# A change to a kernel

A Trainium2 kernel in raw Bass. Each change is traced through the code before it is run; then its result is given, and at the end why.

## The inputs

From the reference program:

~~~python
D_MODEL = 1024
BATCH = 1
SEQ = 1024
DEPTH = 1
DEC_BATCH = 1
DEC_SEQ = 64
PAST_LEN = 128
CHUNK = 64
HEAD_DIM = 64
MIX_WIDTH = D_MODEL
W_A = MIX_WIDTH // 2
W_B = MIX_WIDTH - W_A
H_A = W_A // HEAD_DIM
H_B = W_B // HEAD_DIM
N_PREV_CHUNKS = 8
BAND_CHUNKS = N_PREV_CHUNKS + 1
BAND_PAST = N_PREV_CHUNKS * CHUNK
REL_CLIP = 128
N_REL = 2 * REL_CLIP + 1
Q_BLOCK = 128
N_GROUPS = 4
EXPERTS_PER_GROUP = 8
N_EXPERTS = N_GROUPS * EXPERTS_PER_GROUP
TOP_K_IN_GROUP = 2
D_EXPERT = D_MODEL // 4
IN_COLS = 3 * W_A + H_A + 3 * W_B
SPLITS = (W_A, 2 * W_A, 3 * W_A, 3 * W_A + H_A, 3 * W_A + H_A + W_B, 3 * W_A + H_A + 2 * W_B)
N_MOD = 6
RMS_EPS = 1e-6
ATTN_SCALE = HEAD_DIM ** -0.5
FORGET_BIAS_INIT = 3.0
kernel_name = 'hymba_fox_chunkband_hmoe_stream_step'
~~~

The reference program's inputs, by name, type and shape:

~~~text
x_prompt: float32 [1, 1024, 1024]
x_sample: float32 [1, 64, 1024]
cache_k_a: float32 [1, 1, 128, 8, 64]
cache_v_a: float32 [1, 1, 128, 8, 64]
cache_logf_a: float32 [1, 1, 128, 8]
cache_k_b: float32 [1, 1, 128, 8, 64]
cache_v_b: float32 [1, 1, 128, 8, 64]
c_prompt: float32 [1, 1024]
c_sample: float32 [1, 1024]
w_ada: float32 [1, 1024, 6144]
b_ada: float32 [1, 6144]
norm_mix: float32 [1, 1024]
norm_ffn: float32 [1, 1024]
w_in: float32 [1, 1024, 3080]
b_fgate: float32 [1, 8]
rel_bias: float32 [1, 8, 257]
onorm_a: float32 [1, 512]
onorm_b: float32 [1, 512]
w_out: float32 [1, 1024, 1024]
w_router_group: float32 [1, 1024, 4]
b_router_group: float32 [1, 4]
w_router_expert: float32 [1, 1024, 32]
b_router_expert: float32 [1, 32]
w_gate: float32 [1, 32, 1024, 256]
w_up: float32 [1, 32, 1024, 256]
w_down: float32 [1, 32, 256, 1024]
norm_final: float32 [1024]
~~~

## The kernel

This version passes the check below. Parts that the changes do not touch are left out, as marked.

~~~python
from contextlib import ExitStack
import concourse.bass as bass
from concourse import mybir
F32 = mybir.dt.float32
F32R = mybir.dt.float32r
I32 = mybir.dt.int32
ALU = mybir.AluOpType
ACT = mybir.ActivationFunctionType
AX = mybir.AxisListType
P = 128
D = 1024
NC = D // P
SEQ, DEC, PAST = 1024, 64, 128
NT = SEQ // P
TOK = SEQ + DEC
HD = 64
# ... lines 17 to 19 left out
BAND_TILES = 5
BAND = BAND_TILES * P
NG, EPG, NE = 4, 8, 32
NR = NG + NE
DE = 256
# ... lines 25 to 37 stand in the diff
FAR = 1 << 20
BIG = 1e38
V_C, V_BADA, V_NMIX, V_ONORM, V_NFFN, V_END = 0, 16, 64, 72, 80, 88
K_ID, K_ONES = 0, P
K_PRIG = 2 * P
K_PRIE = K_PRIG + NG
# ... lines 44 to 50 stand in the diff
HALVES = 12
GROUP = 32
HELD = 4
# ... lines 54 to 57 left out
def alone(eng, sem, value, waited):
    eng.wait_ge(sem, value)
    eng.sem_inc(waited, 1)
def ahead(i, j, m):
    return (j + m) % 2, i + (j + m) // 2
def rep(ap, dim, n):
    a = ap.unsqueeze(dim)
    shape = list(a.shape)
    shape[dim] = n
    return a.to_broadcast(shape)
class Scope:
    def __init__(self, nc, ctx, name):
        self.nc, self.ctx, self.name = nc, ctx, name
        self.sems = []
    def sb(self, name, shape, dt=F32):
        return self.ctx.enter_context(self.nc.sbuf_tensor(f"{self.name}_{name}_sb", shape, dt))
    def ps(self, name, shape, dt=F32):
        return self.ctx.enter_context(self.nc.psum_tensor(f"{self.name}_{name}_ps", shape, dt))
    def sem(self, name):
        self.sems.append(self.ctx.enter_context(self.nc.semaphore(f"{self.name}_{name}_sem")))
        return self.sems[-1]
class Own:
    def __init__(self, eng, sem, base=0):
        self.eng, self.sem, self.base, self.n = eng, sem, base, 0
    def __call__(self, ins, wait=True):
        ins.then_inc(self.sem, 1)
        self.n += 1
        if wait:
            self.eng.wait_ge(self.sem, self.base + self.n)
def build(nc, a, o):
    with ExitStack() as ctx:
        keep = Scope(nc, ctx, "keep")
        consts = keep.sb("consts", [P, K_END])
        vecs = keep.sb("vecs", [P, V_END])
        mod = keep.sb("mod", [P, 6, NC, 2])
        rows_all = keep.sb("rows_all", [P, NT + 1, D])
        waited = keep.sem("waited")
        k = dict(
            waited=waited,
            consts=consts, vecs=vecs, mod=mod, rows_all=rows_all,
            forget=nc.dram_tensor("forget_bias", (8, KEYS), F32, kind="Internal").ap(),
            h2=nc.dram_tensor("h2_rows", (TOK, D), F32, kind="Internal").ap(),
            lists=nc.dram_tensor("lists", (LISTS, 4), I32, kind="Internal").ap(),
            yrows=nc.dram_tensor("expert_rows", (2 * TOK, D), F32, kind="Internal").ap(),
        )
        with ExitStack() as attention:
            hT = [attention.enter_context(nc.sbuf_tensor(f"hT_{n}", [P, NC, TOK], F32R)) for n in ("hi", "lo")]
            with ExitStack() as c:
                s = Scope(nc, c, "in")
                modulate_in(nc, s, a, o, k, hT)
                k["past"] = s.sems
            w_scope = Scope(nc, attention, "w_qkv")
            w = dict(raw=w_scope.sb("raw", [P, NC // 2, 3 * P]), hi=w_scope.sb("hi", [P, NC, 3 * P], F32R),
                     lo=w_scope.sb("lo", [P, NC, 3 * P], F32R))
            k["w_ld"], k["w_split"] = w_scope.sem("ld"), w_scope.sem("split")
            for group in ("fox", "band"):
                with ExitStack() as c:
# ... lines 115 to 121 stand in the diff
                experts(nc, Scope(nc, c2, "moe"), a, k)
            with ExitStack() as c2:
                finish(nc, Scope(nc, c2, "fin"), a, o, k, g2)
def modulation_rows(pe, w, sc, out):
    parts = P // GROUP
    for kc in range(NC):
        first = GROUP * (kc % parts)
        ins = pe.matmul(out[first:first + GROUP, :], sc[:, kc, :], w[:, kc, :], start=(kc < parts), stop=(kc >= NC - parts))
    return ins
def modulate_in(nc, s, a, o, k, hT):
    consts, vecs, mod = k["consts"], k["vecs"], k["mod"]
# ... lines 133 to 141 left out
    half = s.sb("minus_half", [P, 1])
# ... lines 143 to 153 left out
    xT_ps = [s.ps(f"xT{j}", [P, NC, P]) for j in range(2)]
    mod_ps = s.ps("mod", [P, 512])
# ... lines 156 to 164 left out
    xT_ready, xT_out_act, xT_out_dve = s.sem("xT_ready"), s.sem("xT_out_act"), s.sem("xT_out_dve")
# ... lines 166 to 169 left out
    own_dve, own_act = s.sem("own_dve"), s.sem("own_act")
# ... lines 171 to 195 left out
    def _(pool):
# ... lines 197 to 204 left out
        def lower(t, j):
            r = rows_of(t)
            pool.wait_ge(hi_done, t + 1)
            cols = bass.ds(t * P, r)
# ... lines 209 to 215 left out
    def _(act):
# ... lines 217 to 220 left out
        def load(t, j):
# ... lines 222 to 226 left out
        own = Own(act, own_act)
# ... lines 228 to 265 left out
    def _(pe):
        pe.wait_ge(silu_done, 1)
        ident = consts[:, K_ID:K_ID + P]
# ... lines 269 to 319 left out
    def _(dve):
        own = Own(dve, own_dve)
# ... lines 322 to 363 left out
        one = consts[0:8, K_ONES:K_ONES + 1]
# ... lines 365 to 371 left out
def unit_keys(group, t):
    if t == NT:
        return [(SEQ, PAST, "cache"), (SEQ + PAST, DEC, NT)]
    first = max(0, t - BAND_TILES + 1) if group == "band" else 0
    return [(b * P, P, b) for b in range(first, t + 1)]
def attend(nc, s, group, a, o, k, hT, w):
    fox = group == "fox"
    consts, rows_all, waited = k["consts"], k["rows_all"], k["waited"]
    g = 0 if fox else 1
    ident = consts[:, K_ID:K_ID + P]
# ... lines 382 to 405 left out
    slot = [t % 4 for t in range(NT)] + [1]
# ... lines 407 to 413 left out
        s.sem(n) for n in ("pT_ready", "pT_out", "o_ready", "oT_out", "back_ready", "rden_done", "o_out"))
# ... lines 415 to 492 left out
    def _(pe):
        with pe.Fori(0, PAIRS) as i:
            def rows(t):
# ... lines 496 to 498 left out
                last = max((v for v in range(t) if slot[v] == slot[t]), default=None)
# ... lines 500 to 541 left out
            def transpose(u):
                (t, h), kb = units[u], keys[u]
                r = rows_of(t)
                alone(pe, exp_done, UNITS * i + u + 1, waited)
                for b0, b1 in chunks[u]:
                    for b in range(b0, b1):
                        m = kb[b][1]
                        ins = pe.transpose(pT_ps[0:m, b, 0:r], probs[u % 2][0:r, b * P:b * P + m], ident[0:r, 0:r])
                    ins.then_inc(pT_ready, 1)
# ... lines 551 to 592 left out
    def _(dve):
# ... lines 594 to 598 left out
        with dve.Fori(0, PAIRS) as i:
# ... lines 600 to 604 left out
            def lower(t):
# ... lines 606 to 609 left out
                if t < TILES:
                    low = q_both[HD:P, :, t * P:t * P + r]
# ... lines 612 to 658 left out
    def _(act):
# ... lines 660 to 667 left out
        with act.Fori(0, PAIRS) as i:
# ... lines 669 to 675 left out
            def upper(t):
# ... lines 677 to 682 left out
                act.activation(k_hi[:, :, k0:k0 + r], bank[:, 2:4, :], ACT.Copy).then_inc(hi_done, 1)
            def exp(u):
                r, n = rows_of(units[u][0]), sum(b[1] for b in keys[u])
                act.wait_ge(max_done, UNITS * i + u + 1)
                act.activation(probs[u % 2][0:r, 0:n], probs[u % 2][0:r, 0:n], ACT.Exp, bias=nmax[0:r, u:u + 1],
                               scale=-1.0, accum_out=denom[0:r, u:u + 1]).then_inc(exp_done, 1)
            def columns_out(at):
                r = rows_of(ORDER[at])
                act.wait_ge(o_ready, TILES * i + at + 1)
                act.activation(oT[:, 0:r], o_ps[at % 2][:, 0:r], ACT.Copy).then_inc(oT_out, 1)
            def rows_out(at):
                t = ORDER[at]
                r = rows_of(t)
                act.wait_ge(back_ready, TILES * i + at + 1)
                act.wait_ge(rden_done, UNITS * i + 2 * at + 2)
                for h in range(2):
                    ins = act.activation(rows_all[0:r, t, bass.ds(i * P + (512 * g + HD * h), HD)],
                                         o_ps[at % 2][0:r, P + HD * h:P + HD * h + HD], ACT.Copy,
                                         scale=rden[0:r, 2 * at + h:2 * at + h + 1])
# ... lines 702 to 710 left out
            for u in range(UNITS):
# ... lines 712 to 715 left out
                elif u % 2 == 0 and u >= 2:
                    columns_out(u // 2 - 1)
# ... lines 718 to 724 stand in the diff
    w_out = s.sb("w_out", [P, NC, D])
    w_r = s.sb("w_r", [P, NC, NR])
    b_r = s.sb("b_r", [P, NR])
    earlier = s.sb("earlier", [P, P])
    g1, sh2, a2 = (s.sb(n, [P, 2, D]) for n in ("gate1_rows", "shift2_rows", "scale2_rows"))
    a2col = s.sb("a2col", [P, NC, 2])
    half = s.sb("minus_half", [P, 2 * NG * 2])
    x = s.sb("x", [P, D])
# ... lines 733 to 739 left out
    h2 = s.sb("h2", [P, D])
# ... lines 741 to 754 left out
    oh = s.sb("oh", [P, 2, NE])
    dv, ev, den = s.sb("dv", [P, 1]), s.sb("ev", [P, 1]), s.sb("den", [P, 1])
    picked = s.sb("picked", [P, NE])
    before = s.sb("before", [P, NE])
    slot = s.sb("slot", [P, NE])
    junk = s.sb("junk", [P, NE])
    slot_f = s.sb("slot_f", [P, 2])
# ... lines 762 to 773 stand in the diff
    ld, gate_cols, gate_ready, gate_out = s.sem("ld"), s.sem("gate_cols"), s.sem("gate_ready"), s.sem("gate_out")
    half_set, scaled, zeroed = s.sem("half_set"), s.sem("scaled"), s.sem("zeroed")
    osq_done, hms_done, hr_done, on_ready = s.sem("osq_done"), s.sem("hms_done"), s.sem("hr_done"), s.sem("on_ready")
    oT_ready, oT_out, y_ready, y_used = s.sem("oT_ready"), s.sem("oT_out"), s.sem("y_ready"), s.sem("y_used")
    x_ld, x1_done, xsq_done, ms_done, rstd_done = (s.sem(n) for n in ("x_ld", "x1_done", "xsq_done", "ms_done", "rstd_done"))
    scaled_h2, h2_ready, h2_stored = s.sem("scaled_h2"), s.sem("h2_ready"), s.sem("h2_stored")
# ... lines 780 to 786 stand in the diff
    GATES = [(G1, g1), (SH2, sh2), (SC2, a2), (G2, g2)]
    LOOP = range(0, NT - 3)
    def over_steps(eng, step):
        for n in range(-3, 0):
            step(n)
        with eng.Fori(LOOP.start, LOOP.stop) as n:
# ... lines 793 to 800 left out
    def _(sp):
        sp.dma_start(w_out[:, :, :], a["w_out"]).then_inc(ld, 16)
        sp.dma_start(w_r[:, :, :], a["w_r"]).then_inc(ld, 16)
        sp.dma_start(b_r[:, :], rep(a["b_r"], 0, P)).then_inc(ld, 16)
        sp.dma_start(earlier[:, :], a["consts"][:, K_BEFORE:K_BEFORE + P]).then_inc(ld, 16)
        def step(n):
            t = n + 1
            if live(t):
                r = rows_of(t)
                sp.wait_ge(x1_done, t)
                sp.dma_start(x[0:r, :], xs if r == DEC else xp[bass.ds(t * P, P), :]).then_inc(x_ld, 16)
            if live(n):
                r = rows_of(n)
                sp.wait_ge(h2_ready, n + 1)
                sp.dma_start(k["h2"][bass.ds(n * P, r), :], h2[0:r, :]).then_inc(h2_stored, 16)
        over_steps(sp, step)
        sp.wait_ge(h2_stored, 16 * (NT + 1))
    @block.gpsimd
    def _(pool):
# ... lines 820 to 825 stand in the diff
                t, r = n + 1, rows_of(n + 1)
                pool.wait_ge(x_ld, 16 * (t + 1))
                pool.wait_ge(y_used, t + 1)
                pool.tensor_tensor(tile_rows(t, r), y[0:r, :], x[0:r, :], ALU.add).then_inc(x1_done, 1)
            if live(n + 3):
                t, r = n + 3, rows_of(n + 3)
                pool.wait_ge(hms_done, t + 1)
                pool.tensor_tensor(hr[0:r, :], hs[0:r, :], half[0:r, :], ALU.pow).then_inc(hr_done, 1)
            if live(n + 1):
                t, r = n + 1, rows_of(n + 1)
                pool.wait_ge(ms_done, t + 1)
                pool.tensor_tensor(rstd[0:r, :], ms[0:r, :], half[0:r, 0:1], ALU.pow).then_inc(rstd_done, 1)
                pool.wait_ge(scaled_h2, t + 1)
                pool.tensor_tensor(h2[0:r, :], h2[0:r, :], sh2[0:r, cond_of(t), :], ALU.add).then_inc(h2_ready, 1)
            if live(n):
                r = rows_of(n)
                alone(pool, slots_done, n + 1, waited)
                for pick in range(2):
                    pool.indirect_dma_start(k["lists"], bass.IndirectOffsetOnAxis(ap=slot_i[0:r, pick:pick + 1], axis=0),
                                            entry[0:r, pick, :], None, bounds_check=LISTS - 1, oob_is_err=False)\
# ... lines 846 to 851 stand in the diff
        for n, (sec, _) in enumerate(GATES):
            for cond in range(2):
# ... lines 854 to 857 left out
                for c in range(NC):
                    col = a2col[:, c, cond:cond + 1] if sec == SC2 else mod[:, sec, c, cond:cond + 1]
# ... lines 860 to 885 left out
        def route(t):
# ... lines 887 to 892 left out
        def positions(t):
# ... lines 894 to 897 left out
            pe.matmul(pos_ps[0:r, 0:NE], ones[:, 0:r], before[:, :], start=False, stop=True).then_inc(pos_ready, 1)
        def step(n):
# ... lines 900 to 903 left out
            if live(n):
                route(n)
# ... lines 906 to 908 left out
                positions(n)
        over_steps(pe, step)
# ... lines 911 to 921 stand in the diff
            _, dst = GATES[m // 2]
            src = (oT_ps, h2T_ps)[m % 2]
            act.wait_ge(gate_ready, m + 1)
            act.activation(dst[:, m % 2, :], src[:, :, :].rearrange("p c n -> p (c n)"), ACT.Copy).then_inc(gate_out, 1)
        def step(n):
            if live(n):
                r = rows_of(n)
                act.wait_ge(h2T_ready, n + 1)
                act.activation(h2T[:, :, 0:r], h2T_ps[:, :, 0:r], ACT.Copy).then_inc(h2T_out, 1)
            if live(n + 2):
                r = rows_of(n + 2)
                act.wait_ge(oT_ready, n + 3)
                act.activation(oT[:, :, 0:r], oT_ps[:, :, 0:r], ACT.Copy).then_inc(oT_out, 1)
# ... lines 935 to 951 left out
    def _(dve):
# ... lines 953 to 958 left out
        dve.tensor_copy(tok[:, :, :], consts[:, K_TOK:K_TOK + 4].rearrange("p (a b) -> p a b", a=2)).then_inc(w_own, 1)
# ... lines 960 to 963 left out
        def gated(t):
# ... lines 965 to 967 left out
            dve.tensor_tensor(y[0:r, :], y_ps[0:r, :], g1[0:r, cond_of(t), :], ALU.mult).then_inc(y_used, 1)
# ... lines 969 to 994 left out
        def pick(t):
# ... lines 996 to 1007 left out
            own(dve.scalar_tensor_tensor(em[0:r, :].rearrange("p (g e) -> p g e", g=NG), rep(pen[0:r, :], 2, EPG), 1e30,
                                         lg[0:r, NG:NR].rearrange("p (g e) -> p g e", g=NG), ALU.mult, ALU.add),
                wait=False)
# ... lines 1011 to 1023 left out
            dve.wait_ge(listed, 32 * t)
# ... lines 1025 to 1054 left out
        index = consts[:, K_TOK:K_TOK + 1]
        own = Own(dve, g_own)
        dve.wait_ge(cnt_ready, 1)
        cnt = pos_ps[:, 64:64 + NE]
        one = ones[:, 0:2 * NE]
        own(dve.tensor_scalar(nb_i[:, :], cnt, float(BLOCK - 1), None, ALU.add))
        own(dve.tensor_scalar(nb_i[:, :], nb_i[:, :], 6, None, ALU.logical_shift_right))
        own(dve.tensor_copy(nb[:, 1, :], nb_i[:, :]))
# ... lines 1063 to 1154 stand in the diff
        if dn is not None:
            eng.dma_start(dn, a["w_dn"][bass.ds(ex, 1)].rearrange("a p k n -> p (a k) n")).then_inc(dn_sem, 16)
    @block.sync
# ... lines 1158 to 1235 stand in the diff
            pe.wait_ge(hidden_done, p + 1)
# ... lines 1237 to 1332 stand in the diff
    ya, yb = s.sb("ya", [P, TILES, D]), s.sb("yb", [P, TILES, D])
    squares = s.sb("squares", [P, D])
    ms, rstd = s.sb("ms", [P, TILES]), s.sb("rstd", [P, TILES])
    half = s.sb("minus_half", [P, 1])
    norm = s.sb("norm", [P, D])
# ... lines 1338 to 1341 left out
        s.sem(n) for n in ("summed", "gated", "x_done", "sq_done", "ms_done", "rstd_done", "out_ready"))
    block = s.ctx.enter_context(nc.Block())
    @block.sync
    def _(sp):
        for t in range(TILES):
            r = rows_of(t)
            sp.dma_start(ya[0:r, t, :], k["yrows"][t * P:t * P + r, :]).then_inc(y_ld[t], 16)
            sp.dma_start(yb[0:r, t, :], k["yrows"][t * P + TOK:t * P + TOK + r, :]).then_inc(y_ld[t], 16)
            if t == 0:
                sp.dma_start(norm[:, :], rep(a["norm_final"], 0, P)).then_inc(norm_ld, 16)
# ... lines 1352 to 1358 left out
    def _(pool):
        pool.memset(half[:, :], -0.5).then_inc(half_set, 1)
        pool.wait_ge(half_set, 1)
        for t in range(TILES):
            r = rows_of(t)
            pool.wait_ge(sq_done, t + 1)
            pool.tensor_scalar(ms[0:r, t:t + 1], ms[0:r, t:t + 1], 1.0 / D, EPS, ALU.mult, ALU.add).then_inc(ms_done, 1)
            pool.wait_ge(ms_done, t + 1)
            pool.tensor_tensor(rstd[0:r, t:t + 1], ms[0:r, t:t + 1], half[0:r, :], ALU.pow).then_inc(rstd_done, 1)
# ... lines 1368 to 1375 left out
    def _(dve):
        def residual(t):
# ... lines 1378 to 1384 left out
            dve.tensor_tensor(y, y, rows_all[0:r, t, :], ALU.add).then_inc(x_done, 1)
# ... lines 1386 to 1396 left out
def constants():
# ... lines 1398 to 1401 left out
    c[:, K_CAUSAL:K_CAUSAL + P] = np.where(j <= i, 0.0, NEG)
    c[:, K_BEFORE:K_BEFORE + P] = i < j
    c[:, K_ONES:K_ONES + P] = 1.0
    c[:, K_PRIG:K_PRIG + NG] = NG - np.arange(NG)
    c[:, K_PRIE:K_PRIE + NE] = NE - np.arange(NE)
# ... lines 1407 to 1412 stand in the diff
    import concourse.bacc as bacc
    from concourse.bass_utils import run_bass_kernel_spmd
# ... lines 1415 to 1424 left out
    vecs = np.concatenate([
# ... lines 1426 to 1467 left out
~~~

## The check

Each version is built for the chip and then run in the instruction-level simulator with its race detector on. The run must end, and the outputs must be finite and agree with the reference within bounds. A version can fail by a data race, a semaphore race, a deadlock, NaN or inf, wrong values, a read of memory that it has not written, or a refusal by the build. The simulator fills memory that was never written with NaN and refuses most reads of bytes that still belong to an earlier tile.

## Change 1, to the kernel above

~~~diff
--- before.py
+++ after.py
@@ -25,13 +25,14 @@
 BLOCK = 64
 NBLK = (2 * TOK + NE * (BLOCK - 1)) // BLOCK
 ROUNDS = (NBLK + 3) // 4
-QUADS = (ROUNDS + 1) // 2
 REGION = TOK
 DUMMY = NE * REGION
 LISTS = DUMMY + P
-SLOTS = 3
-T_START, T_EXPERT, T_SLOT, T_NEED, T_HELD, T_FREE, T_ROUNDS, T_LOADS = 0, 2 * P, 3 * P, 4 * P, 5 * P, 6 * P, 7 * P, 7 * P + 1
-TABLE = 7 * P + 2
+SLOTS = 2
+STEPS = 2 * ROUNDS
+LOOK = STEPS + 6
+T_FIRST, T_EXPERT, T_ROUNDS, T_SLOT, T_NEED, T_HELD, T_FREE, T_LOADS = 0, P, 2 * P, 3 * P, 4 * P, 5 * P, 6 * P, 7 * P
+EARLY, TABLE = 2 * P + 1, 7 * P + 1
 SCALE = HD ** -0.5
 EPS = 1e-6
 NEG = -1e30 / SCALE
@@ -44,7 +45,8 @@
 K_BASE = K_PRIE + NE
 K_TOK = K_BASE + NE
 K_SUM = K_TOK + 4
-K_END = K_SUM + 2
+K_FOLD = K_SUM + 2
+K_END = K_FOLD + 1
 K_CAUSAL, K_BEFORE = K_END, K_END + P
 K_ALL = K_END + 2 * P
 SH1, SC1, G1, SH2, SC2, G2 = range(6)
@@ -115,7 +117,12 @@
                     attend(nc, Scope(nc, c, group), group, a, o, k, hT, w)
         with ExitStack() as c:
             g2 = c.enter_context(nc.sbuf_tensor("gate2_rows", [P, 2, D], F32))
-            k["table"] = c.enter_context(nc.sbuf_tensor("block_table", [1, TABLE], I32))
+            route = Scope(nc, c, "route")
+            k["route"] = dict(
+                table=route.sb("table", [1, TABLE], I32), at=route.sb("at", [P, LOOK], I32),
+                nb=route.sb("nb", [P, 2, NE]), some=route.sb("some", [P, 2 * NE]), ended=route.sb("ended", [P, 2 * NE]),
+                done=route.sb("done", [P, 2, 2 * NE]), steps=route.sb("steps", [P, 1]), cols=route.sb("cols", [P, 8]),
+                x=[route.sb(f"x{j}", [P, D]) for j in range(2)])
             with ExitStack() as c2:
                 mix_out(nc, Scope(nc, c2, "mix"), a, o, k, g2)
             with ExitStack() as c2:
@@ -718,7 +725,7 @@
             columns_out(TILES - 1)
             rows_out(TILES - 1)
 def mix_out(nc, s, a, o, k, g2):
-    consts, vecs, mod, rows_all, table = k["consts"], k["vecs"], k["mod"], k["rows_all"], k["table"]
+    consts, vecs, mod, rows_all, route = k["consts"], k["vecs"], k["mod"], k["rows_all"], k["route"]
     waited = k["waited"]
     ident = consts[:, K_ID:K_ID + P]
     ones = consts[:, K_ONES:K_ONES + P]
@@ -762,12 +769,10 @@
     slot_i = s.sb("slot_i", [P, 2], I32)
     tok = s.sb("tok", [P, 2, 2])
     entry = s.sb("entry", [P, 2, 4], I32)
-    nb_i, half_i, rounds_i = s.sb("nb_i", [P, NE], I32), s.sb("half_i", [P, 1], I32), s.sb("rounds_i", [P, 1], I32)
-    nb = s.sb("nb", [P, 2, NE])
-    first, some, ended, rank = (s.sb(n, [P, 2 * NE]) for n in ("first", "some", "ended", "rank"))
-    done, spare = s.sb("done", [P, 2 * NE]), s.sb("spare", [P, 2 * NE])
-    steps, beyond, at, passed, over, place = (s.sb(n, [P, 1]) for n in ("steps", "beyond", "at", "passed", "over", "place"))
-    cols = s.sb("cols", [P, 9])
+    table, nb, some, ended, done, steps, cols = (route[n] for n in ("table", "nb", "some", "ended", "done", "steps", "cols"))
+    nb_i, half_i = s.sb("nb_i", [P, NE], I32), s.sb("half_i", [P, 1], I32)
+    beyond, spare = s.sb("beyond", [P, 1]), s.sb("spare", [P, 2, 2 * NE])
+    place, at, passed, over = (s.sb(n, [P, 2]) for n in ("place", "at", "passed", "over"))
     oT_ps, h2T_ps = s.ps("oT", [P, NC, P]), s.ps("h2T", [P, NC, P])
     y_ps = s.ps("y", [P, D])
     lg_ps, pos_ps = s.ps("lg", [P, 512]), s.ps("pos", [P, 512])
@@ -780,7 +785,7 @@
     h2T_ready, h2T_out, lg_ready, lg_used = s.sem("h2T_ready"), s.sem("h2T_out"), s.sem("lg_ready"), s.sem("lg_used")
     dg_done, eg_done, dv_done, ev_done = s.sem("dg_done"), s.sem("eg_done"), s.sem("dv_done"), s.sem("ev_done")
     picked_done, pos_ready, slots_done, listed = (s.sem(n) for n in ("picked_done", "pos_ready", "slots_done", "listed"))
-    cols_done, table_ready = s.sem("cols_done"), s.sem("table_ready")
+    cols_done, table_ready, x_zeroed = s.sem("cols_done"), s.sem("table_ready"), s.sem("x_zeroed")
     cnt_ready, own_dve, w_own, g_own = s.sem("cnt_ready"), s.sem("own_dve"), s.sem("w_own"), s.sem("g_own")
     xp, xs = a["x_prompt"][0], a["x_sample"][0]
     block = s.ctx.enter_context(nc.Block())
@@ -820,6 +825,8 @@
         pool.memset(half[:, :], -0.5).then_inc(half_set, 1)
         pool.memset(entry[:, :, :], 0).then_inc(zeroed, 1)
         pool.memset(before[:, :], 0.0).then_inc(zeroed, 1)
+        for j in range(2):
+            pool.memset(route["x"][j][:, :], 0.0).then_inc(x_zeroed, 1)
         pool.wait_ge(half_set, 1)
         def step(n):
             if live(n + 1):
@@ -846,6 +853,7 @@
                         .then_inc(listed, 16)
         over_steps(pool, step)
         pool.wait_ge(listed, 32 * (NT + 1))
+        pool.wait_ge(x_zeroed, 2)
     @block.tensor
     def _(pe):
         pe.wait_ge(gate_cols, 1)
@@ -911,11 +919,14 @@
         pe.wait_ge(slots_done, NT + 1)
         pe.matmul(pos_ps[:, 64:64 + NE], ones, before[:, :], start=True, stop=True).then_inc(cnt_ready, 1)
         pe.wait_ge(cols_done, 1)
-        for n in range(7):
-            pe.matmul(y_ps[0:1, n * P:(n + 1) * P], cols[:, n:n + 1], ident, start=True, stop=True)
-        for n in range(2):
-            ins = pe.matmul(y_ps[0:1, 7 * P + n:7 * P + n + 1], cols[:, 7 + n:8 + n], ident[:, 0:1], start=True, stop=True)
-        ins.then_inc(table_ready, 1)
+        for m in range(2):
+            lane = slice(BLOCK * m, BLOCK * m + BLOCK)
+            pe.matmul(lg_ps[lane, 0:LOOK], cols[:, m:m + 1].to_broadcast([P, BLOCK]), ident[:, 0:LOOK],
+                      start=True, stop=True)
+        for m in range(2):
+            pe.matmul(y_ps[0:1, m * P:(m + 1) * P], cols[:, 2 + m:3 + m], ident, start=True, stop=True)
+        pe.matmul(y_ps[0:1, T_ROUNDS:T_ROUNDS + 1], cols[:, 4:5], ident[:, 0:1], start=True, stop=True)\
+          .then_inc(table_ready, 1)
     @block.scalar
     def _(act):
         for m in range(2 * len(GATES)):
@@ -1063,92 +1074,85 @@
         own(dve.scalar_tensor_tensor(nb[:, 0, :], nb[:, 1, :], 1.0, nb[:, 1, :], ALU.is_gt, ALU.mult))
         own(dve.tensor_tensor(nb[:, 1, :], nb[:, 1, :], nb[:, 0, :], ALU.subtract))
         blocks = nb[:, :, :].rearrange("p a n -> p (a n)")
-        own(dve.tensor_scalar(some[:, :], blocks, 0.0, None, ALU.is_gt))
         own(dve.tensor_tensor_scan(ended[:, :], one, blocks, 0.0, ALU.mult, ALU.add))
-        own(dve.tensor_tensor_scan(rank[:, :], one, some[:, :], 0.0, ALU.mult, ALU.add))
-        own(dve.tensor_tensor(first[:, :], ended[:, :], blocks, ALU.subtract))
-        total = ended[:, 2 * NE - 1:2 * NE]
-        own(dve.tensor_scalar(half_i[:, :], total, 1.0, None, ALU.add))
+        own(dve.tensor_scalar(half_i[:, :], ended[:, 2 * NE - 1:2 * NE], 1.0, None, ALU.add))
         own(dve.tensor_scalar(half_i[:, :], half_i[:, :], 1, None, ALU.logical_shift_right))
         own(dve.tensor_copy(steps[:, :], half_i[:, :]))
-        own(dve.tensor_scalar(rounds_i[:, :], steps[:, :], 1.0, None, ALU.add))
-        own(dve.tensor_scalar(rounds_i[:, :], rounds_i[:, :], 1, None, ALU.logical_shift_right))
-        own(dve.tensor_copy(cols[:, 7:8], rounds_i[:, :]))
-        own(dve.scalar_tensor_tensor(spare[:, :], first[:, :], steps[:, 0:1], some[:, :], ALU.is_lt, ALU.mult))
-        own(dve.tensor_reduce(cols[:, 8:9], spare[:, :], AX.X, ALU.add))
         own(dve.tensor_scalar(beyond[:, :], index, steps[:, 0:1], float(P), ALU.is_ge, ALU.mult))
-        for lane in range(2):
-            own(dve.tensor_tensor(place[:, :], index, (beyond, steps)[lane][:, :], ALU.add))
-            own(dve.tensor_scalar(done[:, :], ended[:, :], place[:, 0:1], None, ALU.is_le))
-            own(dve.tensor_reduce(at[:, :], done[:, :], AX.X, ALU.add))
-            own(dve.tensor_tensor_reduce(spare[:, :], done[:, :], blocks, 1.0, 0.0, ALU.mult, ALU.add, passed[:, :]))
-            own(dve.tensor_tensor(passed[:, :], place[:, :], passed[:, :], ALU.subtract))
-            own(dve.tensor_scalar(passed[:, :], passed[:, :], float(BLOCK), None, ALU.mult))
-            own(dve.tensor_scalar(over[:, :], at[:, :], float(NE), -float(NE), ALU.is_ge, ALU.mult))
-            own(dve.tensor_tensor(at[:, :], at[:, :], over[:, :], ALU.add))
-            own(dve.scalar_tensor_tensor(passed[:, :], at[:, :], float(REGION), passed[:, :], ALU.mult, ALU.add))
-            own(dve.tensor_scalar(cols[:, lane:lane + 1], passed[:, :], float(DUMMY), None, ALU.min))
-            if lane == 1:
-                own(dve.tensor_scalar(cols[:, 2:3], at[:, :], float(NE - 1), None, ALU.min))
-            else:
-                own(dve.tensor_tensor_reduce(spare[:, :], done[:, :], some[:, :], 1.0, 0.0, ALU.mult, ALU.add, place[:, :]))
-                own(dve.tensor_scalar(place[:, :], place[:, :], 1.0, None, ALU.add))
-                own(dve.tensor_tensor(cols[:, 4:5], place[:, :], cols[:, 8:9], ALU.min))
-                own(dve.tensor_scalar(place[:, :], cols[:, 4:5], -1.0, None, ALU.add))
-                own(dve.tensor_scalar(half_i[:, :], place[:, :], 86.0, None, ALU.mult))
-                own(dve.tensor_scalar(half_i[:, :], half_i[:, :], 8, None, ALU.logical_shift_right))
-                own(dve.tensor_copy(over[:, :], half_i[:, :]))
-                own(dve.scalar_tensor_tensor(cols[:, 3:4], over[:, :], -float(SLOTS), place[:, :], ALU.mult, ALU.add))
-        own(dve.tensor_scalar(done[:, :], rank[:, :], index, None, ALU.is_le))
-        own(dve.tensor_reduce(at[:, :], done[:, :], AX.X, ALU.add))
+        dve.tensor_tensor(place[:, 0:1], index, beyond[:, :], ALU.add)
+        own(dve.tensor_tensor(place[:, 1:2], index, steps[:, :], ALU.add))
+        own(dve.tensor_tensor(done[:, :, :], rep(ended[:, :], 1, 2), rep(place[:, :], 2, 2 * NE), ALU.is_le))
+        own(dve.tensor_tensor(spare[:, :, :], done[:, :, :], rep(blocks, 1, 2), ALU.mult), wait=False)
+        own(dve.tensor_reduce(at[:, :], done[:, :, :], AX.X, ALU.add))
+        own(dve.tensor_reduce(passed[:, :], spare[:, :, :], AX.X, ALU.add), wait=False)
         own(dve.tensor_scalar(over[:, :], at[:, :], float(NE), -float(NE), ALU.is_ge, ALU.mult))
+        own(dve.tensor_tensor(passed[:, :], place[:, :], passed[:, :], ALU.subtract), wait=False)
         own(dve.tensor_tensor(at[:, :], at[:, :], over[:, :], ALU.add))
-        own(dve.tensor_scalar(cols[:, 5:6], at[:, :], float(NE - 1), None, ALU.min))
-        own(dve.tensor_scalar(done[:, :], rank[:, :], -1.0, index, ALU.add, ALU.is_le))
-        own(dve.tensor_tensor_reduce(spare[:, :], done[:, :], blocks, 1.0, 0.0, ALU.mult, ALU.add, passed[:, :]))
-        dve.tensor_tensor(cols[:, 6:7], passed[:, :], steps[:, :], ALU.min).then_inc(cols_done, 1)
+        own(dve.scalar_tensor_tensor(passed[:, :], at[:, :], float(REGION // BLOCK), passed[:, :], ALU.mult, ALU.add))
+        own(dve.tensor_scalar(cols[:, 0:2], passed[:, :], float(BLOCK), float(DUMMY), ALU.mult, ALU.min), wait=False)
+        own(dve.tensor_scalar(cols[:, 2:4], at[:, :], float(NE - 1), None, ALU.min), wait=False)
+        own(dve.tensor_scalar(half_i[:, :], steps[:, :], 1.0, None, ALU.add))
+        own(dve.tensor_scalar(half_i[:, :], half_i[:, :], 1, None, ALU.logical_shift_right))
+        dve.tensor_copy(cols[:, 4:5], half_i[:, :]).then_inc(cols_done, 1)
         dve.wait_ge(table_ready, 1)
-        own(dve.tensor_copy(table[:, :], y_ps[0:1, 0:TABLE]))
+        own(dve.tensor_scalar(route["at"][:, :], lg_ps[:, 0:LOOK], consts[:, K_FOLD:K_FOLD + 1], None, ALU.add), wait=False)
+        own(dve.tensor_copy(table[:, 0:EARLY], y_ps[0:1, 0:EARLY]))
 def experts(nc, s, a, k):
-    consts, table, waited = k["consts"], k["table"], k["waited"]
+    consts, waited, route = k["consts"], k["waited"], k["route"]
+    table, nb, some, ended, done, steps, cols = (route[n] for n in ("table", "nb", "some", "ended", "done", "steps", "cols"))
+    at, x = route["at"], route["x"]
     ident = consts[:, K_ID:K_ID + P]
+    index = consts[:, K_TOK:K_TOK + 1]
     a_gu, a_dn = s.sb("a_gu", [P, SLOTS, NC, 2 * DE]), s.sb("a_dn", [P, SLOTS, 2, D])
-    b_gu = [s.sb(f"b_gu{j}", [P, NC, 2 * DE]) for j in range(2)]
-    b_dn = [s.sb(f"b_dn{j}", [P, 2, D]) for j in range(2)]
-    listing = [s.sb(f"listing{j}", [P, 4], I32) for j in range(2)]
-    entry = [s.sb(f"entries{r}", [P, 4], I32) for r in range(4)]
-    x = [s.sb(f"x{j}", [P, D]) for j in range(2)]
+    b_gu = [s.sb(f"b_gu{j}", [P, NC, 2 * DE]) for j in range(3)]
+    b_dn = [s.sb(f"b_dn{j}", [P, 2, D]) for j in range(3)]
+    entry = s.sb("entries", [P, LOOK, 4], I32)
     xT = s.sb("xT", [P, NC, P])
     gate = s.sb("gate", [P, DE])
     hidden = s.sb("hidden", [P, DE])
     hT = s.sb("hT", [P, 2, P])
     y = [s.sb(f"y{j}", [P, D]) for j in range(2)]
+    rank, first, held = (s.sb(n, [P, 2 * NE]) for n in ("rank", "first", "held"))
+    ahead_i = s.sb("ahead_i", [P, 1], I32)
+    count, over = s.sb("count", [P, 1]), s.sb("over", [P, 1])
     xT_ps = s.ps("xT", [P, NC, P])
     gu_ps = [s.ps(f"gu{j}", [P, 512]) for j in range(2)]
     hT_ps = s.ps("hT", [P, 512])
     y_ps = s.ps("y", [P, D])
-    listed, gathered, scattered, gu_ld, dn_ld = (
-        [s.sem(f"{n}{j}") for j in range(2)] for n in ("listed", "gathered", "scattered", "gu_ld", "dn_ld"))
+    listed = [s.sem(f"listed{j}") for j in range(4)]
+    gathered, scattered = ([s.sem(f"{n}{j}") for j in range(2)] for n in ("gathered", "scattered"))
+    gu_ld, dn_ld = ([s.sem(f"{n}{j}") for j in range(3)] for n in ("gu_ld", "dn_ld"))
     slot_ld = [s.sem(f"slot_ld{n}") for n in range(SLOTS)]
-    loaded, copied = s.sem("loaded"), s.sem("copied")
-    cleared, xT_ready, xT_out_act, xT_out_dve = (s.sem(n) for n in ("cleared", "xT_ready", "xT_out_act", "xT_out_dve"))
+    own_dve, cols_done, table_ready, table_set = s.sem("own_dve"), s.sem("cols_done"), s.sem("table_ready"), s.sem("table_set")
+    loaded, xT_ready, xT_out_act, xT_out_dve = (s.sem(n) for n in ("loaded", "xT_ready", "xT_out_act", "xT_out_dve"))
     gu_ready, gate_done, hidden_done, hT_ready, hT_out = (
         s.sem(n) for n in ("gu_ready", "gate_done", "hidden_done", "hT_ready", "hT_out"))
     y_ready, y_out_act, y_out_dve = s.sem("y_ready"), s.sem("y_out_act"), s.sem("y_out_dve")
     block = s.ctx.enter_context(nc.Block())
     LANE = [slice(BLOCK * m, BLOCK * m + BLOCK) for m in range(2)]
     def look(eng, first, n, low, high):
-        return eng.value_load(table[0:1, bass.ds(n + first, 1)], min_val=low, max_val=high)
-    def steps(eng, body):
+        return eng.value_load(table[0:1, first + n:first + n + 1], min_val=low, max_val=high)
+    def in_rounds(eng, body):
         n = look(eng, T_ROUNDS, 0, 1, ROUNDS)
-        with eng.Fori(0, QUADS) as i:
-            for h in range(2):
-                with eng.If(2 * i + h < n):
-                    for j in range(2):
-                        body(4 * i + (2 * h + j), 2 * i + h, j, 2 * h + j, n)
+        for u in range(ROUNDS):
+            if u == 0:
+                body(0, n)
+                body(1, n)
+            else:
+                with eng.If(n > u):
+                    body(2 * u, n)
+                    body(2 * u + 1, n)
                 with eng.Else():
                     eng.nop()
         return n
+    def following(eng, p, n, do):
+        if p // 2 == 0:
+            do()
+        elif p < STEPS:
+            with eng.If(n > p // 2):
+                do()
+            with eng.Else():
+                eng.nop()
     def weights(eng, ex, gu, dn, gu_sem, dn_sem):
         if gu is not None:
             eng.dma_start(gu, a["w_gu"][bass.ds(ex, 1)].rearrange("a p k n -> p (a k) n")).then_inc(gu_sem, 16)
@@ -1158,78 +1162,80 @@
     def _(sp):
         def load(m):
             r = m % SLOTS
-            weights(sp, look(sp, T_HELD, m, 0, NE - 1), a_gu[:, r, :, :], a_dn[:, r, :, :], slot_ld[r], slot_ld[r])
+            ex = look(sp, T_HELD, m, 0, NE - 1) if m else look(sp, T_FIRST, 0, 0, NE - 1)
+            weights(sp, ex, a_gu[:, r, :, :], a_dn[:, r, :, :], slot_ld[r], slot_ld[r])
         def landed(m):
             sp.wait_ge(slot_ld[m % SLOTS], 32 * (m // SLOTS + 1))
             sp.sem_inc(loaded, 1)
-        loads = look(sp, T_LOADS, 0, 1, NE)
         def where(m, body):
             with sp.If(loads > m):
                 body(m)
             with sp.Else():
                 sp.nop()
         def follow(m):
-            last = look(sp, T_FREE, m - SLOTS, 1, 2 * ROUNDS)
+            last = look(sp, T_FREE, m - SLOTS, 1, STEPS)
             alone(sp, y_ready, last, waited)
             load(m)
         load(0)
-        for m in range(1, SLOTS):
-            where(m, load)
+        sp.wait_ge(table_set, 1)
+        loads = look(sp, T_LOADS, 0, 1, NE)
         landed(0)
+        sp.wait_ge(gu_ld[1], 16)
+        where(1, load)
         for m in range(NE - 1):
             where(m + 1, landed)
             if m + SLOTS < NE:
                 where(m + SLOTS, follow)
     @block.gpsimd
     def _(pool):
-        for j in range(2):
-            pool.memset(x[j][:, :], 0.0).then_inc(cleared, 1)
-        pool.wait_ge(cleared, 2)
-        def gather(j, nth):
-            alone(pool, listed[j], 32 * (nth + 1), waited)
-            pool.indirect_dma_start(x[j][:, :], None, k["h2"], bass.IndirectOffsetOnAxis(ap=listing[j][:, 0:1], axis=0),
-                                    bounds_check=TOK - 1, oob_is_err=False).then_inc(gathered[j], 16)
-        def keep_entries(j, r):
-            pool.tensor_copy(entry[r][:, :], listing[j][:, :]).then_inc(copied, 1)
-        for p in range(3):
-            if p == 2:
-                pool.wait_ge(xT_ready, 1)
-            gather(p % 2, p // 2)
-            keep_entries(p % 2, p)
-        def body(p, u, j, r, n):
+        def listing(p):
+            pool.indirect_dma_start(entry[:, p, :], None, k["lists"], bass.IndirectOffsetOnAxis(ap=at[:, p:p + 1], axis=0),
+                                    bounds_check=LISTS - 1, oob_is_err=False).then_inc(listed[p % 4], 16)
+        def gather(p):
+            pool.wait_ge(listed[p % 4], 16 * (p // 4 + 1))
+            pool.indirect_dma_start(x[p % 2][:, :], None, k["h2"], bass.IndirectOffsetOnAxis(ap=entry[:, p, 0:1], axis=0),
+                                    bounds_check=TOK - 1, oob_is_err=False).then_inc(gathered[p % 2], 16)
+        listing(0)
+        listing(1)
+        gather(0)
+        listing(2)
+        gather(1)
+        listing(3)
+        listing(4)
+        pool.wait_ge(xT_ready, 1)
+        gather(2)
+        def body(p, n):
             pool.wait_ge(xT_ready, p + 2)
-            gather(1 - j, u + (j + 1))
+            gather(p + 3)
             pool.wait_ge(y_out_act, p + 1)
-            alone(pool, y_out_dve, p + 1, waited)
-            alone(pool, copied, p + 1, waited)
-            pool.indirect_dma_start(k["yrows"], bass.IndirectOffsetOnAxis(ap=entry[r][:, 1:2], axis=0), y[j][:, :], None,
-                                    bounds_check=2 * TOK - 1, oob_is_err=False).then_inc(scattered[j], 16)
-            alone(pool, scattered[1 - j], 16 * (u + j), waited)
-            keep_entries(1 - j, (r + 3) % 4)
-        n = steps(pool, body)
+            pool.wait_ge(y_out_dve, p + 1)
+            pool.indirect_dma_start(k["yrows"], bass.IndirectOffsetOnAxis(ap=entry[:, p, 1:2], axis=0), y[p % 2][:, :], None,
+                                    bounds_check=2 * TOK - 1, oob_is_err=False).then_inc(scattered[p % 2], 16)
+            listing(p + 5)
+        n = in_rounds(pool, body)
         alone(pool, scattered[0], 16 * n, waited)
         alone(pool, scattered[1], 16 * n, waited)
-        alone(pool, gathered[0], 16 * n + 32, waited)
-        alone(pool, gathered[1], 16 * n + 16, waited)
+        alone(pool, gathered[0], 16 * n + 16, waited)
+        alone(pool, gathered[1], 16 * n + 32, waited)
     @block.tensor
     def _(pe):
-        def transpose_x(j, u):
-            pe.wait_ge(gathered[j], 16 * (u + 1))
+        def transpose_x(p):
+            pe.wait_ge(gathered[p % 2], 16 * (p // 2 + 1))
             for c in range(NC):
-                ins = pe.transpose(xT_ps[:, c, :], x[j][:, c * P:(c + 1) * P], ident)
+                ins = pe.transpose(xT_ps[:, c, :], x[p % 2][:, c * P:(c + 1) * P], ident)
             ins.then_inc(xT_ready, 1)
-        def gate_up(p, u, j):
+        def gate_up(p):
             slot = look(pe, T_SLOT, p, 0, SLOTS - 1)
             need = look(pe, T_NEED, p, 1, NE)
             alone(pe, loaded, need, waited)
-            alone(pe, gu_ld[j], 16 * (u + 1), waited)
-            alone(pe, xT_out_act, p + 1, waited)
+            pe.wait_ge(gu_ld[p % 3], 16 * (p // 3 + 1))
+            pe.wait_ge(xT_out_act, p + 1)
             pe.wait_ge(xT_out_dve, p + 1)
             for c in range(NC):
-                pe.matmul(gu_ps[j][LANE[0], :], xT[:, c, LANE[0]],
+                pe.matmul(gu_ps[p % 2][LANE[0], :], xT[:, c, LANE[0]],
                           a_gu[:, bass.ds(slot, 1), c, :].rearrange("p a n -> p (a n)"),
                           start=(c == 0), stop=(c == NC - 1))
-                ins = pe.matmul(gu_ps[j][LANE[1], :], xT[:, c, LANE[1]], b_gu[j][:, c, :],
+                ins = pe.matmul(gu_ps[p % 2][LANE[1], :], xT[:, c, LANE[1]], b_gu[p % 3][:, c, :],
                                 start=(c == 0), stop=(c == NC - 1))
             ins.then_inc(gu_ready, 1)
         def transpose_hidden(p):
@@ -1237,96 +1243,126 @@
             for c in range(2):
                 ins = pe.transpose(hT_ps[:, c * P:(c + 1) * P], hidden[:, c * P:(c + 1) * P], ident)
             ins.then_inc(hT_ready, 1)
-        def down(p, u, j):
+        def down(p):
             slot = look(pe, T_SLOT, p, 0, SLOTS - 1)
-            alone(pe, dn_ld[j], 16 * (u + 1), waited)
-            alone(pe, hT_out, p + 1, waited)
-            alone(pe, y_out_act, p, waited)
-            pe.wait_ge(y_out_dve, p)
+            pe.wait_ge(dn_ld[p % 3], 16 * (p // 3 + 1))
+            pe.wait_ge(hT_out, p + 1)
+            if p:
+                pe.wait_ge(y_out_act, p)
+                pe.wait_ge(y_out_dve, p)
             for n in range(2):
-                cols = slice(512 * n, 512 * n + 512)
+                half = slice(512 * n, 512 * n + 512)
                 for c in range(2):
-                    pe.matmul(y_ps[LANE[0], cols], hT[:, c, LANE[0]],
-                              a_dn[:, bass.ds(slot, 1), c, cols].rearrange("p a n -> p (a n)"),
+                    pe.matmul(y_ps[LANE[0], half], hT[:, c, LANE[0]],
+                              a_dn[:, bass.ds(slot, 1), c, half].rearrange("p a n -> p (a n)"),
                               start=(c == 0), stop=(c == 1))
-                    ins = pe.matmul(y_ps[LANE[1], cols], hT[:, c, LANE[1]], b_dn[j][:, c, cols],
+                    ins = pe.matmul(y_ps[LANE[1], half], hT[:, c, LANE[1]], b_dn[p % 3][:, c, half],
                                     start=(c == 0), stop=(c == 1))
             ins.then_inc(y_ready, 1)
-        transpose_x(0, 0)
-        gate_up(0, 0, 0)
-        transpose_x(1, 0)
-        def body(p, u, j, r, n):
-            gate_up(p + 1, u + j, 1 - j)
+        pe.wait_ge(cols_done, 1)
+        for m in range(4):
+            pe.matmul(y_ps[0:1, m * P:(m + 1) * P], cols[:, m:m + 1], ident, start=True, stop=True)
+        pe.matmul(y_ps[0:1, 4 * P:4 * P + 1], cols[:, 4:5], ident[:, 0:1], start=True, stop=True).then_inc(table_ready, 1)
+        transpose_x(0)
+        pe.wait_ge(table_set, 1)
+        gate_up(0)
+        transpose_x(1)
+        def body(p, n):
+            following(pe, p + 1, n, lambda: gate_up(p + 1))
             transpose_hidden(p)
-            transpose_x(j, u + 1)
-            down(p, u, j)
-        steps(pe, body)
+            transpose_x(p + 2)
+            down(p)
+        in_rounds(pe, body)
     @block.scalar
     def _(act):
-        def lists(p, j):
-            for m in range(2):
-                start = look(act, T_START + P * m, p, 0, DUMMY)
-                act.dma_start(listing[j][LANE[m], :], k["lists"][bass.ds(start, BLOCK), :]).then_inc(listed[j], 16)
         def expert(p):
             return look(act, T_EXPERT, p, 0, NE - 1)
+        def load_gu(p, ex):
+            weights(act, ex, b_gu[p % 3][:, :, :], None, gu_ld[p % 3], None)
+        def load_dn(p, ex):
+            weights(act, ex, None, b_dn[p % 3][:, :, :], None, dn_ld[p % 3])
         def move_xT(p):
             act.wait_ge(xT_ready, p + 1)
             act.activation(xT[:, 0:4, :], xT_ps[:, 0:4, :], ACT.Copy).then_inc(xT_out_act, 1)
-        def silu(p, j):
+        def silu(p):
             act.wait_ge(gu_ready, p + 1)
-            act.wait_ge(hidden_done, p)
-            act.activation(gate[:, :], gu_ps[j][:, 0:DE], ACT.Silu).then_inc(gate_done, 1)
+            if p:
+                act.wait_ge(hidden_done, p)
+            act.activation(gate[:, :], gu_ps[p % 2][:, 0:DE], ACT.Silu).then_inc(gate_done, 1)
         for p in range(2):
-            lists(p, p)
-            weights(act, expert(p), b_gu[p][:, :, :], b_dn[p][:, :, :], gu_ld[p], dn_ld[p])
+            ex = expert(p)
+            load_gu(p, ex)
+            load_dn(p, ex)
         move_xT(0)
-        act.wait_ge(copied, 1)
-        lists(2, 0)
-        silu(0, 0)
+        n = look(act, T_ROUNDS, 0, 1, ROUNDS)
+        ex = expert(2)
+        def third():
+            load_gu(2, ex)
+            load_dn(2, ex)
+        following(act, 2, n, third)
+        silu(0)
         move_xT(1)
-        act.wait_ge(copied, 2)
-        lists(3, 1)
-        def body(p, u, j, r, n):
-            with act.If(u + 1 < n):
-                weights(act, expert(p + 2), b_gu[j][:, :, :], None, gu_ld[j], None)
-            with act.Else():
-                act.sem_inc(gu_ld[j], 16)
+        def body(p, n):
+            ex = expert(p + 3) if p + 3 < STEPS else None
+            following(act, p + 3, n, lambda: load_gu(p + 3, ex))
             move_xT(p + 2)
-            alone(act, copied, p + 3, waited)
-            lists(p + 4, j)
             act.wait_ge(y_ready, p + 1)
-            alone(act, copied, p + 1, waited)
-            act.activation(y[j][:, 0:512], y_ps[:, 0:512], ACT.Copy, scale=entry[r][:, 2:3].bitcast(F32))               .then_inc(y_out_act, 1)
-            with act.If(u + 1 < n):
-                weights(act, expert(p + 2), None, b_dn[j][:, :, :], None, dn_ld[j])
-            with act.Else():
-                act.nop()
-            silu(p + 1, 1 - j)
-            alone(act, scattered[1 - j], 16 * (u + j), waited)
-        n = steps(act, body)
-        alone(act, listed[0], 32 * n + 64, waited)
-        alone(act, listed[1], 32 * n + 64, waited)
+            if p >= 2:
+                act.wait_ge(scattered[p % 2], 16 * (p // 2))
+            act.activation(y[p % 2][:, 0:512], y_ps[:, 0:512], ACT.Copy, scale=entry[:, p, 2:3].bitcast(F32))\
+               .then_inc(y_out_act, 1)
+            following(act, p + 3, n, lambda: load_dn(p + 3, ex))
+            following(act, p + 1, n, lambda: silu(p + 1))
+        in_rounds(act, body)
     @block.vector
     def _(dve):
+        own = Own(dve, own_dve)
+        blocks = nb[:, :, :].rearrange("p a n -> p (a n)")
+        one = consts[:, K_ONES:K_ONES + 2 * NE]
+        own(dve.tensor_scalar(some[:, :], blocks, 0.0, None, ALU.is_gt))
+        own(dve.tensor_tensor(first[:, :], ended[:, :], blocks, ALU.subtract), wait=False)
+        own(dve.tensor_tensor_scan(rank[:, :], one, some[:, :], 0.0, ALU.mult, ALU.add))
+        own(dve.scalar_tensor_tensor(first[:, :], first[:, :], steps[:, 0:1], some[:, :], ALU.is_lt, ALU.mult))
+        own(dve.tensor_reduce(cols[:, 4:5], first[:, :], AX.X, ALU.add), wait=False)
+        own(dve.tensor_tensor(held[:, :], done[:, 0, :], some[:, :], ALU.mult))
+        own(dve.tensor_reduce(count[:, :], held[:, :], AX.X, ALU.add))
+        own(dve.scalar_tensor_tensor(cols[:, 1:2], count[:, :], 1.0, cols[:, 4:5], ALU.add, ALU.min))
+        own(dve.tensor_scalar(ahead_i[:, :], cols[:, 1:2], 1.0, None, ALU.add))
+        own(dve.tensor_scalar(ahead_i[:, :], ahead_i[:, :], 1, None, ALU.bitwise_and))
+        own(dve.tensor_copy(cols[:, 0:1], ahead_i[:, :]))
+        own(dve.tensor_scalar(held[:, :], rank[:, :], index, None, ALU.is_le))
+        own(dve.tensor_reduce(count[:, :], held[:, :], AX.X, ALU.add))
+        own(dve.tensor_scalar(over[:, :], count[:, :], float(NE), -float(NE), ALU.is_ge, ALU.mult))
+        own(dve.tensor_tensor(count[:, :], count[:, :], over[:, :], ALU.add))
+        own(dve.tensor_scalar(cols[:, 2:3], count[:, :], float(NE - 1), None, ALU.min))
+        own(dve.tensor_scalar(held[:, :], rank[:, :], -1.0, index, ALU.add, ALU.is_le))
+        own(dve.tensor_tensor(held[:, :], held[:, :], blocks, ALU.mult))
+        own(dve.tensor_reduce(count[:, :], held[:, :], AX.X, ALU.add))
+        dve.tensor_tensor(cols[:, 3:4], count[:, :], steps[:, :], ALU.min).then_inc(cols_done, 1)
+        dve.wait_ge(table_ready, 1)
+        dve.tensor_copy(table[:, T_SLOT:TABLE], y_ps[0:1, 0:4 * P + 1]).then_inc(table_set, 1)
         def move_xT(p):
             dve.wait_ge(xT_ready, p + 1)
             dve.tensor_copy(xT[:, 4:8, :], xT_ps[:, 4:8, :]).then_inc(xT_out_dve, 1)
-        def gate_times_up(p, j):
+        def gate_times_up(p):
             dve.wait_ge(gate_done, p + 1)
-            dve.wait_ge(hT_ready, p)
-            dve.tensor_tensor(hidden[:, :], gate[:, :], gu_ps[j][:, DE:2 * DE], ALU.mult).then_inc(hidden_done, 1)
+            if p:
+                dve.wait_ge(hT_ready, p)
+            dve.tensor_tensor(hidden[:, :], gate[:, :], gu_ps[p % 2][:, DE:2 * DE], ALU.mult).then_inc(hidden_done, 1)
         move_xT(0)
-        gate_times_up(0, 0)
+        gate_times_up(0)
         move_xT(1)
-        def body(p, u, j, r, n):
+        def body(p, n):
             dve.wait_ge(hT_ready, p + 1)
             dve.tensor_copy(hT[:, :, :], hT_ps[:, 0:2 * P].rearrange("p (c n) -> p c n", c=2)).then_inc(hT_out, 1)
             move_xT(p + 2)
             dve.wait_ge(y_ready, p + 1)
-            alone(dve, copied, p + 1, waited)
-            dve.tensor_scalar(y[j][:, 512:1024], y_ps[:, 512:1024], entry[r][:, 2:3].bitcast(F32), None, ALU.mult)               .then_inc(y_out_dve, 1)
-            gate_times_up(p + 1, 1 - j)
-        steps(dve, body)
+            if p >= 2:
+                dve.wait_ge(scattered[p % 2], 16 * (p // 2))
+            dve.tensor_scalar(y[p % 2][:, 512:1024], y_ps[:, 512:1024], entry[:, p, 2:3].bitcast(F32), None, ALU.mult)\
+               .then_inc(y_out_dve, 1)
+            following(dve, p + 1, n, lambda: gate_times_up(p + 1))
+        in_rounds(dve, body)
 def finish(nc, s, a, o, k, g2):
     rows_all = k["rows_all"]
     TILES = NT + 1
@@ -1407,6 +1443,7 @@
     c[:, K_BASE:K_BASE + NE] = REGION * np.arange(NE)
     c[:, K_TOK:K_TOK + 4] = np.arange(P)[:, None] + np.array([0, 0, 0, TOK])
     c[:, K_SUM:K_SUM + 2] = i % GROUP == np.arange(2)
+    c[:, K_FOLD:K_FOLD + 1] = i % BLOCK
     return c
 def kernel(**inputs):
     import numpy as np
~~~

### Trace

1. Hunks in order.
- Constants: SLOTS 3→2, new STEPS, LOOK, T_FIRST, EARLY, and a new table layout. K_FOLD is one more const column.
- `build`: `route` now holds table, at, nb, some, ended, done, steps, cols and two x tiles.
- `mix_out`: names are taken from `route`; `place`, `at`, `passed`, `over` become [P,2]; semaphore `x_zeroed`; Pool memsets x; PE writes `lg_ps` and `y_ps[0:1,0:257]`; the DVE chain covers both lanes at once.
- `experts`: three b buffers, two held slots, `entry` [P,40,4], four `listed` semaphores, three `gu_ld`/`dn_ld`; the second half of the table is computed here; loops are unrolled by `in_rounds` and `following`; every engine's body is rewritten.
- `constants`: the K_FOLD column.

2. Sizes. NBLK = 4192//64 = 65, ROUNDS = 17, STEPS = 34, LOOK = 40. REGION//BLOCK = 17 exactly, so `(at*17 + passed)*64` equals the old `at*1088 + 64*passed`. A place past the end gives at = 64, over = -32, at = 32, start 34816 = DUMMY. The largest index is 34816+63, below LISTS. Weights stay at 120 KiB: 3+2 pairs of 24 KiB before, 2+3 after. Space barely grows.

3. Is the `mix_out` DVE chain ordered where `wait=False` stands? `passed` from the reduce is read by the subtract; between them `own(...over...)` waits for a count that includes the reduce. The subtract is read after `own(... at ... over ...)` waits in the same way. `place[:, 0:1]` carries no increment, but the next write on the same FIFO engine does, and that one is waited on. Closed.

4. PE in `mix_out`. `cols[:, m:m+1].to_broadcast([P, BLOCK])` against `ident[:, 0:LOOK]` gives every partition of a lane start(j) for j < 40. Output partitions 0-63 and 64-127 are separate quadrants of one bank. `table_ready` sits on the last matmul, and the Trainium skill's TensorE page states that matmuls complete in program order, so `lg_ps` is finished when DVE adds `K_FOLD`. `table[0:257]` gets lane-0 experts, lane-1 experts and rounds, matching T_FIRST = 0, T_EXPERT = 128, T_ROUNDS = 256.

5. Second half of the table. `table[:, T_SLOT:TABLE]` is 897-384 = 513 wide, matching `y_ps[0:1, 0:4 * P + 1]`. cols 0..4 are slot, need, held, free, loads, in the order of T_SLOT..T_LOADS. Slot = (need+1)&1 = (need-1)%2. `first`, `cols[:,4]`, `held` and `count` each have a wait before their reader. PE waits on `table_set` before `gate_up(0)`, which also protects `y_ps` from `down(0)`. SP reads T_FIRST, already written, before its own `table_set` wait.

6. Held slots. SP order is load 0, landed 0, load 1, landed 1, follow 2, landed 2, follow 3. `slot_ld[0]` has been waited at 32 before follow(2) adds to it. follow(2) waits `y_ready` at T_FREE[0]. No two loads of one slot are in flight together.

7. Could `load_gu(p+3)` overwrite `b_gu[p%3]` while `gate_up(p)` reads it? ACT has already passed `gu_ready, p + 1` in silu(p), so it cannot. `load_dn(p+3)` comes after `y_ready, p + 1`, hence after `down(p)`.

8. Listings. `listed[p % 4]`: listing(4) shares a semaphore with listing(0), which gather(0) waited for. listing(p+5) shares one with p+1, which gather(p+1) waited for. The largest index is 2*17-1+5 = 38 < 40. ACT and DVE read `entry[:, p, 2:3]` without their own wait on `listed`; the chain listed → gather → gathered → transpose → y_ready covers them.

9. x and xT. gather(p+3) writes `x[(p+1)%2]` after `xT_ready, p + 2`, so transpose p+1 is done. Does `transpose_x(2n+1)`, where `gate_up(2n)` is skipped, overwrite `xT_ps` too early? `transpose_hidden(2n-1)` waits `hidden_done`. DVE issues gate_times_up(2n-1) after move_xT(2n), and the `gate_done` it needs comes from ACT after ACT's move_xT(2n). Both readers are therefore ahead.

10. y buffers. Writing `y[p % 2]` waits `scattered[p % 2], 16 * (p // 2)`, which is scatter p-2 complete. p = 2 needs 16 and p = 3 needs 16, both reachable.

11. Pool's tail. The waits there changed: `gathered[0], 16 * n + 16` and `gathered[1], 16 * n + 32`. The question is whether the counts match the gathers issued. The prologue issues gather(0), gather(1), gather(2). body(p) issues gather(p+3) for p = 0..2n-1, so the last is gather(2n+2). Each increments `gathered[p % 2]` by 16.
- n = 1: gathers 0,1,2,3,4. Even 0,2,4 give gathered[0] = 48. Odd 1,3 give gathered[1] = 32. The tail asks gathered[0] ≥ 32 and gathered[1] ≥ 48.
- n = 2: gathers 0..6. gathered[0] = 64, gathered[1] = 48. The tail asks 48 and 64.
- n = 17: gathers 0..36. gathered[0] = 19*16 = 304, gathered[1] = 18*16 = 288. The tail asks 288 and 304.
In general gathered[0] ends at 16n+32 and gathered[1] at 16n+16. The second wait is 16 short for every n.

12. Does anything else raise `gathered[1]`? The only increment is in `gather`, with `p % 2`. `in_rounds` returns the same `n` that bounds the bodies: u = 0 always runs and u ≥ 1 runs if n > u, so there are exactly 2n bodies. The removed lines asked 16n+32 on semaphore 0 and 16n+16 on semaphore 1 with the same gather parities (prologue 0,1,0, then 1-j), which agrees with this count. The new pair is exchanged, so Pool never passes `alone(pool, gathered[1], 16 * n + 32, waited)`.

13. Remaining place: listing(2n+3) and listing(2n+4) are waited on by nobody before the block ends, but Pool never leaves the block, so this stays behind the hang.

14. Weighing. The buffer and semaphore orders in steps 3 to 10 close on printed lines. The exchanged tail counts fail for any routing and any schedule. The forecast is that all steps run, the other engines finish, and Pool waits for ever on `gathered[1]`.

Verdict before the run: it deadlocks (chance of passing: 3 in 100).

### Result

The version deadlocked.

~~~text
DeadlockException: Deadlock detected!
simulate(): machine quiescent with 5 timeline(s) still parked — deadlock:
  The program has branches, so an instruction said to be still to come may never run.
  Core 0: PL is stuck at I-7373 (EventSemaphore): moe_gathered1_sem (Sem232) is 224 and must be >= 240. PL I-7242 (DMACopy, kernel.py:1196) would have added 16, but PL has gone past it and it hasn't run.
  Core 0: DVE is stuck at I-14679 (EventSemaphore, just before kernel.py:1417): barrier_Pool_Activation_PE_DVE_SP_release (Sem97) is 0 and must be >= 1. PL I-14684 (EventSemaphore, just before kernel.py:1396) would add 4, but comes 4 instructions after I-7373, where PL is stuck; 1 more instruction would add to it.
  Core 0: ACT is stuck at I-14675 (EventSemaphore, just before kernel.py:1410): barrier_Pool_Activation_PE_DVE_SP_release (Sem97) is 0 and must be >= 1. PL I-14684 (EventSemaphore, just before kernel.py:1396) would add 4, but comes 4 instructions after I-7373, where PL is stuck; 1 more instruction would add to it.
  Core 0: PE is stuck at I-14677 (EventSemaphore): barrier_Pool_Activation_PE_DVE_SP_release (Sem97) is 0 and must be >= 1. PL I-14684 (EventSemaphore, just before kernel.py:1396) would add 4, but comes 4 instructions after I-7373, where PL is stuck; 1 more instruction would add to it.
  ... the rest is left out
~~~

## Trying a fix

Steps 11 and 12 found it: `moe_gathered1_sem` stops at 224 and the tail asks 240, so n is 13; the other engines await Pool's barrier. Swapping the addends cures that. Step 13's two unawaited listings also get a tail wait, hence two parity semaphores with counts linear in n.

~~~diff
--- before.py
+++ after.py
@@ -1120,5 +1120,5 @@
     hT_ps = s.ps("hT", [P, 512])
     y_ps = s.ps("y", [P, D])
-    listed = [s.sem(f"listed{j}") for j in range(4)]
+    listed = [s.sem(f"listed{j}") for j in range(2)]
     gathered, scattered = ([s.sem(f"{n}{j}") for j in range(2)] for n in ("gathered", "scattered"))
     gu_ld, dn_ld = ([s.sem(f"{n}{j}") for j in range(3)] for n in ("gu_ld", "dn_ld"))
@@ -1191,7 +1191,7 @@
         def listing(p):
             pool.indirect_dma_start(entry[:, p, :], None, k["lists"], bass.IndirectOffsetOnAxis(ap=at[:, p:p + 1], axis=0),
-                                    bounds_check=LISTS - 1, oob_is_err=False).then_inc(listed[p % 4], 16)
+                                    bounds_check=LISTS - 1, oob_is_err=False).then_inc(listed[p % 2], 16)
         def gather(p):
-            pool.wait_ge(listed[p % 4], 16 * (p // 4 + 1))
+            pool.wait_ge(listed[p % 2], 16 * (p // 2 + 1))
             pool.indirect_dma_start(x[p % 2][:, :], None, k["h2"], bass.IndirectOffsetOnAxis(ap=entry[:, p, 0:1], axis=0),
                                     bounds_check=TOK - 1, oob_is_err=False).then_inc(gathered[p % 2], 16)
@@ -1202,7 +1202,7 @@
         gather(1)
         listing(3)
-        listing(4)
         pool.wait_ge(xT_ready, 1)
         gather(2)
+        listing(4)
         def body(p, n):
             pool.wait_ge(xT_ready, p + 2)
@@ -1216,6 +1216,8 @@
         alone(pool, scattered[0], 16 * n, waited)
         alone(pool, scattered[1], 16 * n, waited)
-        alone(pool, gathered[0], 16 * n + 16, waited)
-        alone(pool, gathered[1], 16 * n + 32, waited)
+        alone(pool, gathered[0], 16 * n + 32, waited)
+        alone(pool, gathered[1], 16 * n + 16, waited)
+        alone(pool, listed[0], 16 * n + 48, waited)
+        alone(pool, listed[1], 16 * n + 32, waited)
     @block.tensor
     def _(pe):
~~~

The gather totals become 16n+32 and 16n+16, as issued. Listings 0 to 2n+4 give 16n+48 even and 16n+32 odd. Moving `listing(4)` behind `gather(2)` makes every listing follow the wait for its predecessor on that semaphore, so no partial count mixes. The new risk is a wrong listing count, which recounts well for n = 1. Wrong values or a race in the finish that the hang hid remains possible. Chance of passing: 88 in 100.

The patched version passed the check.

The run confirms that Pool leaves its block and the check passes; the patched version was not run on a chip. Restoring the two gather totals cures the fault. The `listed` waits close step 13's gap, but no run tested them alone, nor showed that they were needed. The patch uses two `listed` semaphores in place of four, and issues `listing(4)` only after the wait for `xT_ready` and after `gather(2)` is issued.

## Why change 1 failed

The rule is that a closing wait must not ask more than prologue and bodies add, or it never passes; where no other wait covers the last transfer, it must not ask less either, or that transfer is left unawaited. It comes from the code's arithmetic. The removed Pool tail kept it for the gathers, and ACT's removed waits of `32 * n + 64` kept it for the listings. A chip would be harmed too (not run): the Trainium skill's hang page lists unsatisfiable semaphore waits as a cause of hangs.

The trace in hindsight. Step 11 decided it and step 12 holds: no other line adds to `gathered[1]`. Step 13 also holds: nothing in the block waited on `listed` for listings 2n+3 and 2n+4. The first run stopped before that gap could matter. The steps did not draw the other consequence of the exchange: the wait on `gathered[0]` asked 16 less than the total, and PE transposes only up to 2n+1, so no wait on `gathered[0]` in the block asked for `gather(2n+2)`. The restored total of 16n+32 covers it.

To carry over. When a software-pipelined DMA loop is rewritten, recount for each semaphore parity the issues of prologue plus bodies, for a general trip count n, and compare them with every closing wait.
